# A change to a kernel

A Trainium2 kernel in raw Bass. Each change is traced through the code before it is run; then its result is given, and at the end why.

## The inputs

From the reference program:

~~~python
D_MODEL = 1024
BATCH = 1
SEQ = 2048
DEPTH = 1
DEC_BATCH = 8
DEC_SEQ = 4
PAST_LEN = 4096
PAGE_SIZE = 128
HEAD_DIM = 64
D_ATT = D_MODEL // 2
N_HEADS = D_ATT // HEAD_DIM
N_KV_HEADS = 2
IDX_HEADS = 4
IDX_DIM = 64
TOPK_MAX = 256
Q_BLOCK = 128
N_BUCKETS = 32
MAX_DISTANCE = 128
D_SSD = D_MODEL - D_ATT
SSD_HEAD_DIM = 64
SSD_HEADS = D_SSD // SSD_HEAD_DIM
SSD_GROUPS = 2
D_STATE = 64
CONV_W = 4
CONV_DIM = D_SSD + 2 * SSD_GROUPS * D_STATE
SSD_CHUNK = 128
N_EXPERT_GROUPS = 4
EXPERTS_PER_GROUP = 8
N_EXPERTS = N_EXPERT_GROUPS * EXPERTS_PER_GROUP
TOP_K_INNER = 2
D_EXPERT = D_MODEL // 2
ROW_BLOCK = 128
EPS = 1e-6
SPLIT_SIZES = (D_ATT, N_KV_HEADS * HEAD_DIM, N_KV_HEADS * HEAD_DIM, IDX_HEADS * IDX_DIM, IDX_DIM, IDX_HEADS, D_SSD, CONV_DIM, SSD_HEADS)
IN_DIM = D_ATT + 4 * N_KV_HEADS * HEAD_DIM // 2 + IDX_HEADS * IDX_DIM + IDX_DIM + IDX_HEADS + D_SSD + CONV_DIM + SSD_HEADS
kernel_name = 'hymba_dsa_ssd_hier_moe_step'
~~~

The reference program's inputs, by name, type and shape:

~~~text
x_prompt: float32 [1, 2048, 1024]
x_sample: float32 [8, 4, 1024]
cache_k: float32 [1, 320, 128, 2, 64]
cache_v: float32 [1, 320, 128, 2, 64]
cache_kidx: float32 [1, 320, 128, 64]
state_conv: float32 [1, 8, 3, 768]
state_ssm: float32 [1, 8, 8, 64, 64]
page_table: int32 [8, 32]
rel_bias: float32 [32, 8]
norm1_w: float32 [1, 1024]
w_in: float32 [1, 1024, 2380]
conv_w: float32 [1, 4, 768]
conv_b: float32 [1, 768]
dt_bias: float32 [1, 8]
a_log: float32 [1, 8]
d_skip: float32 [1, 8]
ssd_norm_w: float32 [1, 512]
w_out: float32 [1, 1024, 1024]
norm2_w: float32 [1, 1024]
w_router_group: float32 [1, 1024, 4]
b_router_group: float32 [1, 4]
w_router_expert: float32 [1, 1024, 32]
b_router_expert: float32 [1, 32]
w_gate: float32 [1, 32, 1024, 512]
w_up: float32 [1, 32, 1024, 512]
w_down: float32 [1, 32, 512, 1024]
norm_f_w: float32 [1024]
~~~

## The kernel

This version passes the check below. Parts that the changes do not touch are left out, as marked.

~~~python
from contextlib import ExitStack
import numpy as np
import concourse.bass as bass
from concourse import mybir
F32 = mybir.dt.float32
I32 = mybir.dt.int32
U32 = mybir.dt.uint32
BF16 = mybir.dt.bfloat16
ALU = mybir.AluOpType
ACT = mybir.ActivationFunctionType
AX = mybir.AxisListType
ds = bass.ds
P = 128
D = 1024
KD = D // P
SEQ = 2048
DEC_B, DEC_T = 8, 4
DEC = DEC_B * DEC_T
TOK = SEQ + DEC
# ... lines 20 to 24 left out
HD = 64
HEADS, KVH, IDXH = 8, 2, 4
TOPK = 256
SSD_H, SSD_G, STATE = 8, 2, 64
CONV_DIM = 768
CT = CONV_DIM // P
XBC0, Z0, DT0 = 1604, 1092, 2372
IN_DIM = 2380
NEXP = 32
# ... lines 34 to 38 left out
BR = 64
MAXBLK = 98
GROUP = 4
GW = GROUP * P
NG = TILES // GROUP
BUCKETS = 32
BITS = 31
FREE = 2
# ... lines 47 to 55 left out
def constants():
# ... lines 57 to 63 left out
    same = d[:, None] // DEC_T == d[None, :] // DEC_T
# ... lines 65 to 95 left out
    cols, at = {}, 0
# ... lines 97 to 104 left out
ROWK = 8
PER = P * ROWK // PAGE
MG = NPAGE // PER
PSEG = PAST // MG
SEG = PSEG + DEC_T
def picks():
# ... lines 111 to 123 left out
    cols, at = {}, 0
# ... lines 125 to 128 left out
PICK, PK = picks()
SHIFTS = np.arange(BITS - 1, -1, -1)
BITROW = np.ascontiguousarray(np.broadcast_to(np.concatenate([1 << SHIFTS, [0], SHIFTS, [0]]).astype(np.int32), (P, 2 * (BITS + 1))))
class Alloc:
    def __init__(self, nc, stage):
        self.nc, self.stage, self.ctx, self.sems = nc, stage, ExitStack(), []
# ... lines 135 to 145 left out
    def sem(self, name):
        sem = self.nc.alloc_semaphore(name=f"{self.stage}_{name}")
        self.sems.append(sem)
        return sem
    def block(self):
        return self.ctx.enter_context(self.nc.Block())
def bc(ap, shape):
    return ap.to_broadcast(list(shape))
# ... lines 154 to 156 left out
def load_down(sp, io, buf, e, sem):
    sp.dma_start(buf[:], io["w_down"][0, e].rearrange("(k p) f -> p k f", p=P)).then_inc(sem, 16)
def project(nc, io, keep):
    with Alloc(nc, "pj") as a:
        w = a.sb("w", [P, KD, IN_DIM])
        x = a.sb("x", [P, GROUP, D])
        junk = keep["xs"][:, 0:D]
        xT = a.sb("xT", [P, KD, GW])
        stage = a.sb("stage", [P, 2, GW])
        qis = a.sb("qis", [P, 2, GW])
        xst = a.sb("xst", [P, 2, 3 + GW])
        halo = a.sb("halo", [P, CT, 3])
        act = a.sb("act", [P, 2, GW])
        rows = a.sb("rows", [P, GROUP, P])
        zst = a.sb("zst", [P, 2, 512])
        n1 = a.sb("n1", [P, KD])
        cw = a.sb("cw", [P, CT, 5])
        ssq = a.sb("ssq", [P, GROUP])
        ms = a.sb("ms", [P, GROUP])
        rstd = a.sb("rstd", [P, GROUP])
# ... lines 177 to 184 stand in the diff
        ub, xb, cand, took = (a.sb(n, [P, GROUP], I32) for n in ("ub", "xb", "cand", "took"))
        lo16, hi16 = a.sb("lo16", [P, SHARE], I32), a.sb("hi16", [P, SHARE], I32)
        cnt, lim, need, low = (a.sb(n, [P, GROUP]) for n in ("cnt", "lim", "need", "low"))
        zero = a.sb("zero", [P, 1])
        rb, rb31 = a.sb("rb", [BUCKETS, HEADS]), a.sb("rb31", [BUCKETS, HEADS])
        rl = U[:, 0:IDXH * 512].rearrange("p (h n) -> p h n", h=IDXH)
        hits = [U[:, n * (MASKN // 2):(n + 1) * (MASKN // 2)].bitcast(BF16) for n in range(GROUP)]
        eq, cum = U[:, 0:MASKN], U[:, MASKN:2 * MASKN]
        vec = U[:, 0:HEADS * 384].rearrange("p (h c) -> p h c", c=384)
        rbb = sc[0:BUCKETS, 0:HEADS * P].rearrange("p (h c) -> p h c", c=P)
        tp = [a.ps(f"tp{n}") for n in range(2)]
# ... lines 196 to 217 stand in the diff
            return at, at + BESIDE[g][m]
        def steps_rows(g, s):
            at = sum(BESIDE[g]) + sum(ROWS[g][0:s])
# ... lines 221 to 226 stand in the diff
        def row_of(h, s):
            at = sum(keys(h, j) for j in range(s))
            return sc[:, at:at + keys(h, s)]
        def blocks_before(h, s, kc):
            return GROUP * sum(range(1, h + 1)) + s * (h + 1) + kc
        def width(h, s, kc):
            return GW if kc < h else P * (s + 1)
# ... lines 234 to 238 left out
        def _(sp):
            for s in range(GROUP):
                sp.dma_start(x[:, s, :], xp[0, s * P:(s + 1) * P, :]).then_inc(x_in[s], 16)
            sp.dma_start(rb[:], io["rel_bias"]).then_inc(par_in, 16)
# ... lines 243 to 249 stand in the diff
            sp.dma_start(bits_i[:], io["bitrow"]).then_inc(bits_in, 16)
            for k in range(KD):
                sp.dma_start(w[:, k, Z0:IN_DIM], io["w_in"][0, k * P:(k + 1) * P, Z0:IN_DIM]).then_inc(w_b, 16)
# ... lines 253 to 255 left out
            def store_masks(h):
                for s in range(GROUP):
                    sp.wait_ge(mask_ok, GROUP * h + s + 1)
                    sp.dma_start(io["mask"][GROUP * h + s][:, 0:keys(h, s)], row_of(h, s)).then_inc(mask_st, 16)
            for g in range(NG):
# ... lines 261 to 271 left out
                t0 = g * GW
                for m in range(4):
                    sp.wait_ge(cm_free, FREE + use_chunk(g, m) + 1)
                    sp.dma_start(io["qT"][m][:, t0:t0 + GW], stage[:, m % 2, :]).then_inc(st_out[m % 2], 16)
                if g + 1 == NG:
                    sp.wait_ge(cm_free, FREE + use_chunk(g, 6) + 1)
                    for m in range(2):
                        sp.dma_start(io["qiT"][m][:, t0:t0 + GW], qis[:, m, :]).then_inc(qi_st, 16)
                for m in range(CT):
                    sp.wait_ge(silud, CT * g + m + 1)
                    sp.dma_start(io["xactT"][m, :, t0:t0 + GW], act[:, m % 2, :]).then_inc(act_out[m % 2], 16)
                for s in range(GROUP):
                    n = g * GROUP + s
                    r0 = n * P
                    sp.wait_ge(rw_free, FREE + n + 1)
                    sp.dma_start(io["k_prompt"].rearrange("l b t g d -> (l b t) (g d)")[r0:r0 + P, :], rows[:, s, :]).then_inc(row_out_st[s], 16)
                    sp.dma_start(io["v_prompt"].rearrange("l b t g d -> (l b t) (g d)")[r0:r0 + P, :], keep["V"][:, n, :]).then_inc(row_out_st[s], 16)
                    sp.dma_start(io["kidx_prompt"].rearrange("l b t d -> (l b t) d")[r0:r0 + P, :], kid[:, s, :]).then_inc(row_out_st[s], 16)
                    sp.wait_ge(z_free, FREE + n + 1)
                    sp.dma_start(io["z"][r0:r0 + P, :], zst[:, s % 2, :]).then_inc(z_out[s % 2], 16)
# ... lines 292 to 306 stand in the diff
                sp.wait_ge(act_out[i], 16 * CT // 2 * NG)
                sp.wait_ge(z_out[i], 16 * 2 * NG)
            for s in range(GROUP):
                sp.wait_ge(row_out_st[s], 48 * NG)
            sp.wait_ge(qi_st, 32)
# ... lines 312 to 314 left out
        def _(pool):
            pool.memset(half[:], -0.5)
            pool.memset(halo[:], 0.0).then_inc(powd, 1)
# ... lines 318 to 324 left out
            def conv(g, m):
                n = CT // 2 * g + m // 2
                here, dst = xst[:, m % 2, :], act[:, m % 2, :]
# ... lines 328 to 336 left out
                for j in range(1, 4):
                    pool.tensor_scalar(tap[:], here[:, j:j + GW], cw[:, m, j:j + 1], None, ALU.mult)
                    pool.drain()
                    ins = pool.tensor_tensor(dst, dst, tap[:], ALU.add)
# ... lines 341 to 352 left out
        def _(v):
# ... lines 354 to 356 left out
            v.wait_ge(par_in, 16 * 3)
            v.tensor_tensor(rb[:], rb[:], rb31[:], ALU.subtract)
            v.drain()
            v.tensor_copy(rbb, bc(rb[:].unsqueeze(2), [BUCKETS, HEADS, P])).then_inc(rb_ok, 1)
            v.sem_inc(xt_ready, FREE)
            v.sem_inc(rw_free, FREE)
# ... lines 363 to 365 left out
            def turned_out(g, parts, subs):
                for s in range(subs):
                    for hf in range(2):
                        v.wait_ge(turned, 2 * (g * GROUP + s) + hf + 1)
# ... lines 370 to 381 stand in the diff
                v.tensor_copy(here[:, 0:3], halo[:, m, :])
                v.wait_ge(cm_free, FREE + use_chunk(g, 8 + m) + 1)
                v.drain()
# ... lines 385 to 391 stand in the diff
                    v.wait_ge(row_out_st[s], 48 * (n // GROUP))
                src = rw[s % 2]
                v.tensor_copy(rows[0:parts, s, :], src[0:parts, 0:128])
                v.tensor_copy(keep["V"][0:parts, n, :], src[0:parts, 128:256])
# ... lines 396 to 406 stand in the diff
                    wd = width(h, s, kc)
                    dst = row[:, GW * kc:GW * kc + wd]
                    v.drain()
                    if kc == h:
                        if s:
                            v.memset(dst[:, 0:P * s], 0.0)
                        v.tensor_scalar(dst[:, P * s:wd], keep["before"], LOW, None, ALU.mult)
                    for hd in range(IDXH):
                        weight = keep["widx"][:, GROUP * h + s, hd:hd + 1]
                        v.drain()
                        v.wait_ge(relu_ok, IDXH * blocks_before(h, s, kc) + hd + 1)
                        if kc < h and hd == 0:
# ... lines 419 to 439 left out
            def steps(h, k0, k1):
                for k in range(k0, k1):
                    v.scalar_tensor_tensor(cand[:], ub[:], bits_i[:, k:k + 1], xb[:], ALU.bitwise_or, ALU.bitwise_xor)
                    v.drain().then_inc(cand_ok, 1)
                    count(h, by_vector(h), ALU.is_lt)
                    v.drain()
                    v.wait_ge(acnt_ok, BITS * h + k + 1)
                    v.tensor_tensor(took[:], cnt[:], lim[:], ALU.is_le)
                    v.drain()
                    shift = bits_i[:, BITS + 1 + k:BITS + 2 + k]
                    v.scalar_tensor_tensor(ub[:], took[:], shift, ub[:], ALU.logical_shift_left, ALU.bitwise_or)
                    v.drain()
            def masks(h):
                mine = slice(by_scalar(h)[0], GROUP)
                part = slice(0, GROUP - mine.start)
                v.tensor_tensor(cand[:], ub[:], xb[:], ALU.bitwise_xor)
                v.drain()
                count(h, by_scalar(h), ALU.is_gt)
                v.drain()
                v.tensor_scalar(took[:, mine], cnt[:, mine], float(TOPK), None, ALU.is_ge)
                v.tensor_scalar(lo16[:, part], ub[:, mine], 0xFFFF, None, ALU.bitwise_and)
                v.tensor_scalar(hi16[:, part], ub[:, mine], 16, None, ALU.logical_shift_right)
                v.drain()
                v.tensor_tensor(lo16[:, part], lo16[:, part], took[:, mine], ALU.add)
                v.drain()
                v.tensor_scalar(took[:, mine], lo16[:, part], 16, None, ALU.logical_shift_right)
                v.tensor_scalar(lo16[:, part], lo16[:, part], 0xFFFF, None, ALU.bitwise_and)
                v.drain()
                v.tensor_tensor(hi16[:, part], hi16[:, part], took[:, mine], ALU.add)
                v.drain()
                v.tensor_scalar(hi16[:, part], hi16[:, part], 16, None, ALU.logical_shift_left)
                v.drain()
                v.tensor_tensor(ub[:, mine], hi16[:, part], lo16[:, part], ALU.bitwise_or)
                v.drain()
                v.tensor_tensor(cand[:, mine], ub[:, mine], xb[:, mine], ALU.bitwise_xor)
                if h == 0:
                    v.memset(cand[:, 0:TOPK // P].bitcast(F32), -3.0e38)
                v.drain()
                count(h, range(GROUP), ALU.is_gt)
                v.tensor_scalar(low[:], cand[:].bitcast(F32), 0.5 * LOW, None, ALU.max)
                v.drain()
                v.tensor_scalar(need[:], cnt[:], -1.0, float(TOPK), ALU.mult, ALU.add)
                v.drain()
                for s in range(GROUP):
                    n = keys(h, s)
                    drop_mask(v, row_of(h, s), cand[:, s:s + 1].bitcast(F32), need[:, s:s + 1], low[:, s:s + 1],
                              eq[:, 0:n], cum[:, 0:n], bc(zero[:], [P, n])).then_inc(mask_ok, 1)
            means(0, P, GROUP)
            turned_out(0, P, GROUP)
            for h in range(HEADS):
                v.wait_ge(vec_ok, h + 1)
                v.tensor_copy(vec[:, h, :], zp[h % 2][:, 0:384]).then_inc(vec_cp, 1)
            v.wait_ge(bits_in, 16 * 6)
            for g in range(NG):
# ... lines 494 to 499 stand in the diff
                        index_scores(h, s)
                    sign(h)
                for m in range(14):
                    if g:
# ... lines 504 to 537 stand in the diff
            act_e.wait_ge(normed, 1)
            act_e.sem_inc(cm_free, FREE)
            act_e.sem_inc(z_free, FREE)
            def squares(g, parts, subs):
                for s in range(subs):
                    act_e.drain()
                    act_e.wait_ge(x_in[s], 16 * g + 16)
# ... lines 545 to 570 stand in the diff
                        act_e.wait_ge(conved_p if m % 2 else conved_v, q // 2)
# ... lines 572 to 582 stand in the diff
                if n >= 2:
                    act_e.wait_ge(z_out[s % 2], 16 * (n // 2))
                act_e.activation(zst[:, s % 2, :], zp[s % 2][:], ACT.Copy).then_inc(z_free, 1)
            def positive(h, s, kc):
                b = blocks_before(h, s, kc)
                for hd in range(IDXH):
                    act_e.wait_ge(idx_ok, IDXH * b + hd + 1)
                    if b:
                        act_e.wait_ge(sc_ok, IDXH * (b - 1) + hd + 1)
                    bank = (rw if hd < 2 else zp)[hd % 2]
                    act_e.activation(rl[:, hd, 0:width(h, s, kc)], bank[:, 0:width(h, s, kc)], ACT.Relu).then_inc(relu_ok, 1)
            def steps(h, k0, k1):
                for k in range(k0, k1):
                    act_e.wait_ge(cand_ok, BITS * h + k + 1)
                    for s in by_scalar(h):
                        act_e.activation(hits[s][:, 0:keys(h, s)], row_of(h, s), ACT.Sign, bias=cand[:, s:s + 1].bitcast(F32),
                                         scale=-1.0, accum_out=cnt[:, s:s + 1])
                    act_e.drain().then_inc(acnt_ok, 1)
            squares(0, P, GROUP)
            for g in range(NG):
# ... lines 603 to 616 stand in the diff
                    if g:
                        steps(h, *steps_beside(g, m))
                silu(g, CT - 2)
                silu(g, CT - 1)
                if g + 1 < NG:
                    squares(g + 1, P, GROUP)
                for s in range(GROUP):
                    z_copy(g * GROUP + s, s)
                    if g:
                        steps(h, *steps_rows(g, s))
# ... lines 627 to 642 stand in the diff
            ident = keep["ident"]
            def turn(n, s, parts):
                pe.wait_ge(normed, n + 2)
                for hf in range(2):
                    pe.wait_ge(xt_ready, 2 * n + hf + 1)
                    for k in range(4):
                        mm = pe.transpose(tp[hf][:, k * P:k * P + parts], x[0:parts, s, (4 * hf + k) * P:(4 * hf + k + 1) * P],
                                          ident[0:parts, 0:parts])
                    mm.then_inc(turned, 1)
            def chan_cols(m):
# ... lines 653 to 656 left out
                return ({4: 512, 5: 768, 6: 768 + P}.get(m, XBC0 + (m - 8) * P),), P
            def chunk(g, m, width_, k0=0, k1=KD):
                u = use_chunk(g, m)
                starts, cols = chan_cols(m)
                if k0 == 0:
                    pe.wait_ge(cm_free, u + 1)
                for k in range(k0, k1):
                    for n, c0 in enumerate(starts):
                        mm = pe.matmul(cm[u % 2][cols * n:cols * n + cols, 0:width_], w[:, k, c0:c0 + cols], xT[:, k, 0:width_],
                                       start=(k == 0), stop=(k == KD - 1))
                if k1 == KD:
                    mm.then_inc(cm_done, 1)
            def index_products(h, s, kc):
                wd = width(h, s, kc)
                b = blocks_before(h, s, kc)
                for h0 in (0, 2):
                    if b:
                        pe.wait_ge(relu_ok, IDXH * (b - 1) + h0 + 2)
                    for hd in (h0, h0 + 1):
                        hs = slice(HD * (hd % 2), HD * (hd % 2) + HD)
                        bank = (rw if hd < 2 else zp)[hd % 2]
                        pe.matmul(bank[:, 0:wd], qis[hs, hd // 2, P * s:P * s + P], keep["kiT"][hs, GW * kc:GW * kc + wd],
                                  start=True, stop=True).then_inc(idx_ok, 1)
            def token_major(n, s, parts):
                pe.wait_ge(rw_free, n + 1)
                for c0, c1, o in ((512, 768, 0), (1024, Z0, 256), (DT0, IN_DIM, 324)):
                    for k in range(KD):
                        mm = pe.matmul(rw[s % 2][0:parts, o:o + c1 - c0], xT[:, k, s * P:s * P + parts], w[:, k, c0:c1],
                                       start=(k == 0), stop=(k == KD - 1))
                mm.then_inc(rw_done, 1)
                pe.wait_ge(z_free, n + 1)
# ... lines 688 to 698 stand in the diff
                    pe.wait_ge(vec_cp, h - 1)
                pe.matmul(zp[h % 2][:, 0:384], rbb[:, h, :], keep["bucket_prompt"][0:BUCKETS, :], start=True, stop=True).then_inc(vec_ok, 1)
                if h == 1:
                    for s in range(GROUP):
                        turn(s, s, P)
            for g in range(NG):
# ... lines 705 to 707 left out
                pe.wait_ge(xt_ready, (g + 1) * (2 * GROUP) + FREE)
                if g:
                    pe.wait_ge(rw_free, FREE + GROUP * g)
# ... lines 711 to 716 stand in the diff
                    blocks = blocks_beside(g, m)
                    chunk(g, CHUNKS[m], GW, 0, KD // 2)
# ... lines 719 to 725 stand in the diff
                    pe.wait_ge(relu_ok, IDXH * blocks_before(g, 0, 0))
# ... lines 727 to 748 stand in the diff
        H2 = SSD_H // SSD_G
        ones = a.sb("ones", [P, P])
        after = a.sb("after", [P, P])
# ... lines 752 to 771 left out
        xw = a.sb("xw", [P, SSD_H, HD])
        xD = a.sb("xD", [P, SSD_H, HD])
        brow = a.sb("brow", [P, P])
        dec = a.sb("dec", [P, SSD_H, P])
# ... lines 776 to 781 left out
        S = a.sb("S", [P, H2, HD])
# ... lines 783 to 785 left out
        par_in, xa_in, z_in = a.sem("par_in"), [a.sem(f"xa_in{n}") for n in range(2)], [a.sem(f"z_in{n}") for n in range(2)]
# ... lines 787 to 869 left out
        def _(v):
# ... lines 871 to 873 left out
            v.tensor_copy(ident_b[:], keep["ident"])
# ... lines 875 to 877 left out
            v.tensor_tensor(vv[:], keep["dtr"][:], bc(dtb[:].unsqueeze(1), full), ALU.add)
# ... lines 879 to 908 left out
            def scale(c):
# ... lines 910 to 916 left out
            def chunk(j, b, more):
                c = 2 * j + b
                per = lambda t: bc(t[:, ds(c, 1), :].squeeze(1).unsqueeze(2), hd)
                v.wait_ge(brow_ok, c + 1)
                for n in range(2):
                    v.wait_ge(dec_ok, 2 * c + n + 1)
                    g3 = bc(pb[:, P + n * P:2 * P + n * P].unsqueeze(1), [P, 4, P])
                    v.tensor_tensor(dec[:, 4 * n:4 * n + 4, :], dec[:, 4 * n:4 * n + 4, :], g3, ALU.mult).then_inc(w_ok, 1)
                v.wait_ge(yo_ok, c + 1)
                v.tensor_tensor(y[:], pyo[:].rearrange("p (h d) -> p h d", d=HD), per(eacs), ALU.mult)
                for g in range(2):
                    gs = slice(HD * g, HD * g + HD)
                    v.tensor_tensor(S[gs], S[gs], bc(cdec[gs, ds(c, 1), H2 * g:H2 * g + H2].squeeze(1).unsqueeze(2), [HD, H2, HD]), ALU.mult)
                v.drain()
                v.tensor_tensor(y[:], y[:], xD[:], ALU.add)
                v.wait_ge(st_ok, c + 2)
                v.tensor_tensor(S[:], S[:], pst[:, 0:256].rearrange("p (h d) -> p h d", d=HD), ALU.add).then_inc(s_new, 1)
                v.drain()
                v.wait_ge(yd_ok, c + 2)
                v.tensor_tensor(y[:], y[:], pyd[:].rearrange("p (h d) -> p h d", d=HD), ALU.add)
                v.drain()
                v.wait_ge(silu_ok, c + 1)
                v.tensor_tensor(y[:], y[:], zc[:, b, :].rearrange("p (h d) -> p h d", d=HD), ALU.mult).then_inc(y_raw, 1)
                if more:
                    scale(c + 1)
                v.wait_ge(sq_ok, 2 * c + 2)
                v.tensor_scalar(ms[:], ssq[:], 1.0 / 256, EPS, ALU.mult, ALU.add).then_inc(ms_ok, 1)
                v.wait_ge(pow_ok, c + 1)
                v.wait_ge(y_stored, c + 1)
                for g in range(2):
                    ins = v.scalar_tensor_tensor(yo_sb[:, b, 256 * g:256 * g + 256], y[:, 4 * g:4 * g + 4, :].rearrange("p h d -> p (h d)"),
                                                 rstd[:, g:g + 1], normw[:, 256 * g:256 * g + 256], ALU.mult, ALU.mult)
                ins.then_inc(y_ok, 1)
                v.drain()
# ... lines 951 to 957 left out
        def _(pe):
            ident = keep["ident"]
# ... lines 960 to 1013 left out
def ssd_sample(nc, io, keep):
    with Alloc(nc, "sd") as a:
# ... lines 1016 to 1021 left out
        S = a.sb("S", [P, B8, 256])
# ... lines 1023 to 1028 left out
        dec = a.sb("dec", [R, SSD_H, R])
        cdec = a.sb("cdec", [P, B8, SSD_H])
        acs, rest, wend, eacs = (a.sb(n, [R, SSD_H]) for n in ("acs", "rest", "wend", "eacs"))
        xdt, xw, xD, y = (a.sb(n, [R, SSD_H, HD]) for n in ("xdt", "xw", "xD", "y"))
# ... lines 1033 to 1035 left out
        par_in, raw_in, prep_v, smalls, sums, rows_ok, seg_ok, s_turned, s_copied, exps, segexp, scaled, w_ok, yo_ok, yd_ok, st_ok, s_new, y_raw, sq_ok, ms_ok, pow_ok, y_ok, o_turned, o_copied, stored = (
            a.sem(n) for n in ("par_in", "raw_in", "prep_v", "smalls", "sums", "rows_ok", "seg_ok", "s_turned", "s_copied", "exps", "segexp",
                               "scaled", "w_ok", "yo_ok", "yd_ok", "st_ok", "s_new", "y_raw", "sq_ok", "ms_ok", "pow_ok", "y_ok", "o_turned",
                               "o_copied", "stored"))
        block = a.block()
        cd = keep["dec"]
        upto, same, nafter, inb = cd[0:R, 0:R], cd[0:R, R:2 * R], cd[0:R, 2 * R:3 * R], cd[0:R, 3 * R:3 * R + B8]
        dt, dA = keep["dt"][0:R, TILES, :], keep["dA"][0:R, TILES, :]
        xd = keep["xactd"]
# ... lines 1045 to 1086 left out
        def _(v):
# ... lines 1088 to 1124 left out
            for n in range(4):
                ins = v.tensor_tensor(S[:, 2 * n:2 * n + 2, :], S[:, 2 * n:2 * n + 2, :], tb[n][:].rearrange("p (b q) -> p b q", q=256), ALU.add)
# ... lines 1127 to 1132 left out
            v.tensor_tensor(y[:], y[:], keep["zd"][:].rearrange("p (h d) -> p h d", d=HD), ALU.mult).then_inc(y_raw, 1)
# ... lines 1134 to 1136 left out
            for g in range(2):
                ins = v.scalar_tensor_tensor(yo[:, 256 * g:256 * g + 256], y[:, 4 * g:4 * g + 4, :].rearrange("p h d -> p (h d)"),
# ... lines 1139 to 1141 left out
        def _(pe):
            ident = keep["ident"]
# ... lines 1144 to 1189 left out
PSEG = PAST // 4
SEG = PSEG + DEC_T
def score_sample(nc, io, keep):
    with Alloc(nc, "ss") as a:
        B, T = DEC_B, DEC_T
# ... lines 1195 to 1198 left out
        kid = a.sb("kid", [P, B, MG, ROWK * HD])
# ... lines 1200 to 1246 left out
            v.tensor_scalar(idx[:].rearrange("p b m -> p (b m)"), pts[:], float(PAGE // ROWK), pick[:, PK["row"][0]:PK["row"][1]], ALU.mult, ALU.add).then_inc(sm["idx_ok"], 1)
# ... lines 1248 to 1254 left out
                    v.tensor_copy(qib[HD * half:HD * half + HD, :, T * h:T * h + T], keep["qiTd"][hs, h // 2, :].rearrange("p (b t) -> p b t", t=T))
# ... lines 1256 to 1274 left out
        def _(pe):
            ident = keep["ident"]
            def shift(b):
                at = PK["shift"][0] + T * (B - 1 - b)
# ... lines 1279 to 1352 left out
def attend_prompt(nc, io, keep):
    with Alloc(nc, "ap") as a:
# ... lines 1355 to 1363 left out
        L = a.sb("L", [P, 2, 2, SEQ])
        PT = a.sb("PT", [P, 2, SEQ])
        zero = a.sb("zero", [P, 1])
        last = a.sb("last", [P, 2, 2, 512])
# ... lines 1368 to 1372 left out
        R = a.sb("R", [P, 512])
# ... lines 1374 to 1384 left out
        par_in, bias_in, relu_ok, sc_ok, near_ok, masked = (a.sem(n) for n in ("par_in", "bias_in", "relu_ok", "sc_ok", "near_ok", "masked"))
# ... lines 1386 to 1396 left out
        def row_of(s):
            at = sum(keys(j) for j in range(s))
# ... lines 1399 to 1401 left out
        def pieces(i):
            n = P * (i + 1)
            first = n % 512 or 512
            return [(0, first)] + [(o, 512) for o in range(first, n, 512)]
        def blocks(i):
            n = P * (i + 1)
            return [(o, min(512, n - o)) for o in range(0, n, 512)]
        def index_block(n):
            s, kc = n // NG, n % NG
# ... lines 1411 to 1460 left out
        def _(pool):
# ... lines 1462 to 1488 left out
            def scale(i):
# ... lines 1490 to 1513 left out
        def _(s_):
# ... lines 1515 to 1522 left out
            def count(step):
                s_.wait_ge(cand_ok, step + 1)
                for i in range(MINE, GROUP):
                    s_.activation(hits[i][:, 0:keys(i)], row_of(i), ACT.Sign, bias=cand[:, i:i + 1].bitcast(F32),
                                  scale=-1.0, accum_out=cnt[:, i:i + 1])
# ... lines 1528 to 1573 left out
                    v.tensor_scalar(dst[:, P * s:w], keep["before"], LOW, None, ALU.mult)
# ... lines 1575 to 1790 left out
def attend_sample(nc, io, keep):
    with Alloc(nc, "as") as a:
        B, T = DEC_B, DEC_T
        R = HEADS * T
        K = a.sb("K", [P, 2, MG, ROWK * P])
        V = a.sb("V", [P, 2, MG, ROWK * P])
        KT = a.sb("KT", [P, PAST])
        L = a.sb("L", [P, SEG])
# ... lines 1799 to 1924 left out
                    v.tensor_copy(qbd[gs, :, g, c, :], keep["qTd"][gs, c, :].rearrange("p (b t) -> p b t", t=T))
# ... lines 1926 to 1979 left out
            def masks(b):
                if b:
                    pe.wait_ge(sm["exp_ok"], b)
                    pe.wait_ge(sm["o_ok"], b)
                for i in range(2):
                    pe.matmul(SB[:, i, :], msel[:, b, :], x[:, 512 * i:512 * i + 512], start=True, stop=False)
                pe.matmul(M[:, 0:T], msel[:, b, :], x[:, PSEG:SEG], start=True, stop=False)
# ... lines 1987 to 2078 left out
        tp = [a.ps(f"tp{n}") for n in range(2)]
# ... lines 2080 to 2281 left out
            v.tensor_copy(keep["blocks"][0:1, 1:NEXP + 1], incl[0:1, :])
# ... lines 2283 to 2345 left out
        rows = a.sb("rows", [P, MAXBLK + 1], I32)
        cur = a.sb("cur", [P, 1], I32)
        xg = a.sb("xg", [P, D // 2])
        xT = a.sb("xT", [P, 4, 2, BR])
# ... lines 2350 to 2354 left out
        tp, pgu, ph, py = a.ps("tp"), a.ps("pgu"), a.ps("ph"), a.ps("py")
# ... lines 2356 to 2518 left out
        par_in, mixed, sq_ok, ms_ok, pow_ok, o_ok = (a.sem(n) for n in ("par_in", "mixed", "sq_ok", "ms_ok", "pow_ok", "o_ok"))
# ... lines 2520 to 2602 left out
def trunk_step(nc, io, stages=99):
# ... lines 2604 to 2607 left out
    io["blocks"] = nc.dram_tensor("blocks", (1, NEXP + 1), I32).ap()
    with Alloc(nc, "keep") as a:
        keep = {
            "const": a.sb("const", [P, CONST.shape[1]]),
            "kT": a.sb("kT", [P, TOK]), "kiT": a.sb("kiT", [P, TOK]), "V": a.sb("V", [P, TILES + 1, P]),
            "widx": a.sb("widx", [P, TILES + 1, IDXH]), "dtr": a.sb("dtr", [P, TILES + 1, SSD_H]),
            "xactd": a.sb("xactd", [P, CT, DEC]), "qTd": a.sb("qTd", [P, 4, DEC]), "qiTd": a.sb("qiTd", [P, 2, DEC]),
            "zd": a.sb("zd", [DEC, 512]), "dt": a.sb("dt", [P, TILES + 1, SSD_H]), "dA": a.sb("dA", [P, TILES + 1, SSD_H]),
# ... lines 2616 to 2622 left out
        for k, (c0, c1) in CCOL.items():
# ... lines 2624 to 2657 left out
    io, arrays = {}, {}
# ... lines 2659 to 2661 left out
        io[name] = nc.dram_tensor(f"in_{name}", arr.shape, _mybir.dt.from_np(arr.dtype), kind="ExternalInput").ap()
    for name, arr in (("const", CONST), ("pick", PICK), ("bitrow", BITROW)):
        arrays[f"in_{name}"] = arr
        io[name] = nc.dram_tensor(f"in_{name}", arr.shape, _mybir.dt.from_np(arr.dtype), kind="ExternalInput").ap()
    for name, shape in OUTPUTS:
        io[name] = nc.dram_tensor(f"out_{name}", shape, _mybir.dt.float32, kind="ExternalOutput").ap()
# ... lines 2668 to 2670 left out
~~~

## The check

Each version is built for the chip and then run in the instruction-level simulator with its race detector on. The run must end, and the outputs must be finite and agree with the reference within bounds. A version can fail by a data race, a semaphore race, a deadlock, NaN or inf, wrong values, a read of memory that it has not written, or a refusal by the build. The simulator fills memory that was never written with NaN and refuses most reads of bytes that still belong to an earlier tile. The race detector takes semaphore waits and drains, with what follows from them, as order. Queue order serves between TensorE's matmuls and transposes, except in the row-tile case below; on another engine it does not order a compute instruction's write after an earlier compute instruction's read, whatever the distance. It also counts as data races, when nothing orders them, two engines on one PSUM bank and 32-partition quadrant, reads included; two matmuls from different row tiles of one tiling mode into one bank and quadrant; and two Pool instructions in which different Q7 cores both read or both write the same 16 partitions, the cores being counted from each operand's start partition. A wait on an engine's compute instruction covers its earlier compute instructions. Most reads of SBUF or PSUM bytes last written under another tensor's name are refused, padding included.

## Change 1, to the kernel above

~~~diff
--- before.py
+++ after.py
@@ -177,8 +177,9 @@
         half = a.sb("half", [P, GROUP])
         kid = a.sb("kid", [P, GROUP, HD])
         tap = a.sb("tap", [P, GW])
-        xdec = tap[:, 0:CT * 7 * DEC_B].rearrange("p (m n) -> p m n", m=CT)
-        xtail, ctail, scst = x[0:DEC, 2, 0:CONV_DIM], x[0:3, 1, 0:CONV_DIM], x[0:3 * DEC_B, 3, 0:CONV_DIM]
+        xdec = tap[:, 0:CT * 7 * DEC_B].rearrange("p (m b j) -> p m b j", m=CT, j=7)
+        dk, ctail, scst = x[:, 2, 0:CONV_DIM], x[0:3 * CT, 1, 0:P], x[0:3 * DEC_B, 3, 0:CONV_DIM]
+        dprod = x[:, 1, 2 * P:2 * P + CT * DEC].rearrange("p (m b t) -> p m b t", m=CT, t=DEC_T)
         sc = a.sb("sc", [P, MASKW])
         U = a.sb("U", [P, 2 * MASKN])
         bits_i = a.sb("bits_i", [P, 2 * (BITS + 1)], I32)
@@ -196,22 +197,22 @@
         cm = [a.ps(f"cm{n}") for n in range(2)]
         rw = [a.ps(f"rw{n}") for n in range(2)]
         zp = [a.ps(f"zp{n}") for n in range(2)]
-        w_a, w_b, par_in, sc_in, bits_in = (a.sem(n) for n in ("w_a", "w_b", "par_in", "sc_in", "bits_in"))
+        w_q, w_a, w_b, par_in, sc_in, bits_in = (a.sem(n) for n in ("w_q", "w_a", "w_b", "par_in", "sc_in", "bits_in"))
         x_in = [a.sem(f"x_in{s}") for s in range(GROUP)]
         names = ("sq", "mean", "powd", "normed", "turned", "xt_ready", "cm_done", "cm_free", "conved_v", "conved_p", "silud", "rw_done", "rw_free",
-                 "z_done", "z_free", "st_turned", "st_copied", "raw_done", "raw_free", "last_out", "qi_st")
+                 "z_done", "z_free", "st_turned", "st_copied", "d_done", "d_copied", "d_turned", "d_act", "d_conv", "tail_t", "tail_ok", "last_out", "qi_st")
         (sq, mean, powd, normed, turned, xt_ready, cm_done, cm_free, conved_v, conved_p, silud, rw_done, rw_free,
-         z_done, z_free, st_turned, st_copied, raw_done, raw_free, last_out, qi_st) = (a.sem(n) for n in names)
+         z_done, z_free, st_turned, st_copied, d_done, d_copied, d_turned, d_act, d_conv, tail_t, tail_ok, last_out, qi_st) = (a.sem(n) for n in names)
         st_out, act_out, z_out = ([a.sem(f"{n}{i}") for i in range(2)] for n in ("st_out", "act_out", "z_out"))
         row_out_st = [a.sem(f"row_st{s}") for s in range(GROUP)]
         rb_ok, vec_ok, vec_cp, skew_w, idx_ok, relu_ok = (a.sem(n) for n in ("rb_ok", "vec_ok", "vec_cp", "skew_w", "idx_ok", "relu_ok"))
         sc_ok, cand_ok, acnt_ok, mask_ok, mask_st = (a.sem(n) for n in ("sc_ok", "cand_ok", "acnt_ok", "mask_ok", "mask_st"))
         block = a.block()
         xp, xs = io["x_prompt"], io["x_sample"]
-        CHUNKS = (0, 1, 2, 3, 4, 7, 5, 6, 8, 9, 10, 11, 12, 13)
+        CHUNKS = (0, 1, 2, 3, 4, 7, 8, 5, 6, 9, 10, 11, 12, 13)
         def use_chunk(g, m):
             return 14 * g + CHUNKS.index(m)
-        BESIDE = {1: [0, 0] + [3] * 10 + [1, 0], 2: [0] * 4 + [2] * 10, 3: [0] * 6 + [2, 1] * 4}
+        BESIDE = {1: [0, 0] + [3] * 10 + [1, 0], 2: [0] * 4 + [2] * 10, 3: [0] * 7 + [2, 1, 2, 2, 1, 2, 2]}
         ROWS = {1: [0, 0, 0, 0], 2: [4, 4, 3, 0], 3: [3, 3, 3, 3]}
         def steps_beside(g, m):
             at = sum(BESIDE[g][0:m])
@@ -221,6 +222,8 @@
             return at, at + ROWS[g][s]
         def blocks_beside(g, m):
             every = [(s, kc) for s in range(GROUP) for kc in range(g)]
+            if g + 1 == NG:
+                return every[3 * (m - 3):3 * (m - 3) + 3] if m >= 3 else []
             return every[2 * m:2 * m + 2]
         def keys(h, s):
             return GW * h + P * (s + 1)
@@ -243,7 +246,9 @@
             sp.dma_start(rb31[:], io["rel_bias"][BUCKETS - 1:BUCKETS, :].to_broadcast([BUCKETS, HEADS])).then_inc(par_in, 16)
             sp.dma_start(n1[:], io["norm1_w"][0].rearrange("(k p) -> p k", p=P), allow_slow_non_contiguous=True).then_inc(par_in, 16)
             for k in range(KD):
-                sp.dma_start(w[:, k, 0:Z0], io["w_in"][0, k * P:(k + 1) * P, 0:Z0]).then_inc(w_a, 16)
+                sp.dma_start(w[:, k, 0:512], io["w_in"][0, k * P:(k + 1) * P, 0:512]).then_inc(w_q, 16)
+            for k in range(KD):
+                sp.dma_start(w[:, k, 512:Z0], io["w_in"][0, k * P:(k + 1) * P, 512:Z0]).then_inc(w_a, 16)
             for j in range(4):
                 sp.dma_start(cw[:, :, j], io["conv_w"][0, j].rearrange("(m p) -> p m", p=P), allow_slow_non_contiguous=True).then_inc(bits_in, 16)
             sp.dma_start(cw[:, :, 4], io["conv_b"][0].rearrange("(m p) -> p m", p=P), allow_slow_non_contiguous=True).then_inc(bits_in, 16)
@@ -292,15 +297,14 @@
                 if g == 1:
                     store_masks(0)
             n = NG * GROUP
-            sp.wait_ge(rw_free, FREE + n + 1)
-            sp.dma_start(io["k_sample"].rearrange("l b t g d -> (l b t) (g d)"), rows[0:DEC, 0, :]).then_inc(last_out, 16)
-            sp.dma_start(io["v_sample"].rearrange("l b t g d -> (l b t) (g d)"), keep["V"][0:DEC, n, :]).then_inc(last_out, 16)
-            sp.dma_start(io["kidx_sample"].rearrange("l b t d -> (l b t) d"), kid[0:DEC, 0, :]).then_inc(last_out, 16)
-            sp.wait_ge(raw_free, 2)
-            sp.dma_start(io["conv_prompt"][0, 0], ctail).then_inc(last_out, 16)
-            sp.wait_ge(raw_free, 4)
+            sp.wait_ge(tail_ok, 1)
+            sp.dma_start(io["conv_prompt"][0, 0].rearrange("j (m c) -> m j c", m=CT), ctail).then_inc(last_out, 16)
+            sp.wait_ge(d_copied, 5)
+            sp.dma_start(io["k_sample"].rearrange("l b t g d -> (l b t) (g d)"), dk[DEC:2 * DEC, 0:P]).then_inc(last_out, 16)
+            sp.dma_start(io["v_sample"].rearrange("l b t g d -> (l b t) (g d)"), dk[DEC:2 * DEC, P:2 * P]).then_inc(last_out, 16)
+            sp.dma_start(io["kidx_sample"].rearrange("l b t d -> (l b t) d"), dk[DEC:2 * DEC, 512:512 + HD]).then_inc(last_out, 16)
             for b in range(DEC_B):
-                sp.dma_start(io["conv_sample"][0, b], xtail[b * DEC_T + 1:(b + 1) * DEC_T, :]).then_inc(last_out, 16)
+                sp.dma_start(io["conv_sample"][0, b], dk[3 * DEC + b * DEC_T + 1:3 * DEC + (b + 1) * DEC_T, :]).then_inc(last_out, 16)
             sp.wait_ge(last_out, 16 * (4 + DEC_B))
             for i in range(2):
                 sp.wait_ge(st_out[i], 16 * 2 * NG)
@@ -370,12 +374,6 @@
                         v.tensor_tensor(xT[:, 4 * hf:4 * hf + 4, s * P:s * P + parts],
                                         tp[hf][:].rearrange("p (k t) -> p k t", t=P)[:, :, 0:parts],
                                         bc(n1[:, 4 * hf:4 * hf + 4].unsqueeze(2), [P, 4, parts]), ALU.mult).then_inc(xt_ready, 1)
-            def taps(m, src, dst):
-                v.tensor_scalar(dst, src(0), cw[:, m, 0:1], cw[:, m, 4:5], ALU.mult, ALU.add)
-                for j in range(1, 4):
-                    v.drain()
-                    ins = v.scalar_tensor_tensor(dst, src(j), cw[:, m, j:j + 1], dst, ALU.mult, ALU.add)
-                ins.then_inc(conved_v, 1)
             def conv(g, m):
                 n = CT // 2 * g + m // 2
                 here = xst[:, m % 2, :]
@@ -385,7 +383,12 @@
                 v.tensor_copy(halo[:, m, :], here[:, GW:GW + 3])
                 if n:
                     v.wait_ge(act_out[m % 2], 16 * n)
-                taps(m, lambda j: here[:, j:j + GW], act[:, m % 2, :])
+                dst = act[:, m % 2, :]
+                v.tensor_scalar(dst, here[:, 0:GW], cw[:, m, 0:1], cw[:, m, 4:5], ALU.mult, ALU.add)
+                for j in range(1, 4):
+                    v.drain()
+                    ins = v.scalar_tensor_tensor(dst, here[:, j:j + GW], cw[:, m, j:j + 1], dst, ALU.mult, ALU.add)
+                ins.then_inc(conved_v, 1)
             def row_out(n, s, parts):
                 v.wait_ge(rw_done, n + 1)
                 if n >= GROUP:
@@ -396,11 +399,6 @@
                 v.tensor_copy(kid[0:parts, s, :], src[0:parts, 256:320])
                 v.tensor_scalar(keep["widx"][0:parts, n, :], src[0:parts, 320:324], 0.0625, None, ALU.mult)
                 v.tensor_copy(keep["dtr"][0:parts, n, :], src[0:parts, 324:332]).then_inc(rw_free, 1)
-            def raw_out(n):
-                v.wait_ge(raw_done, n + 1)
-                dst = ctail if n < 2 else xtail
-                rws = 3 if n < 2 else DEC
-                v.tensor_copy(dst[:, (n % 2) * 384:(n % 2) * 384 + 384], zp[n % 2][0:rws, 0:384]).then_inc(raw_free, 1)
             def index_scores(h, s):
                 row = row_of(h, s)
                 for kc in range(h + 1):
@@ -494,6 +492,8 @@
                 h = g - 1
                 if g:
                     turned_out(g, P, GROUP)
+                    if g == 3:
+                        masks(h - 1)
                     if h:
                         v.wait_ge(mask_st, 16 * GROUP * h)
                     for s in range(GROUP):
@@ -504,34 +504,53 @@
                         steps(h, *steps_beside(g, m))
                     if m in (9, 11, 13):
                         conv(g, m - 9)
+                if g == 1:
+                    masks(h)
                 if g + 1 < NG:
                     means(g + 1, P, (g + 2) * GROUP)
                 for s in range(GROUP):
-                    if g == 1 and s == 0:
-                        masks(h)
                     row_out(g * GROUP + s, s, P)
                     if g:
                         steps(h, *steps_rows(g, s))
-                if g == 2:
-                    masks(h)
-            raw_out(0)
-            raw_out(1)
-            xw = xdec.rearrange("p m (b j) -> p m b j", j=7)
-            for m in range(CT):
-                v.wait_ge(st_turned, m + 1)
-                v.tensor_copy(xw[:, m, :, 0:3], zp[m % 2][:, 0:24].rearrange("p (b j) -> p b j", j=3)).then_inc(st_copied, 1)
+            v.wait_ge(conved_p, CT // 2 * NG)
+            v.wait_ge(tail_t, 1)
+            v.tensor_copy(ctail, cm[0][0:3 * CT, 0:P]).then_inc(tail_ok, 1)
+            v.wait_ge(st_turned, 1)
+            v.tensor_copy(xdec[:, :, :, 0:3], cm[1][:, 0:CT * 3 * DEC_B].rearrange("p (m b j) -> p m b j", m=CT, j=3)).then_inc(st_copied, 1)
             means(NG, DEC, NG * GROUP + 1)
             last = sum(BESIDE[NG - 1]) + sum(ROWS[NG - 1])
             steps(NG - 2, last, last + 2)
             turned_out(NG, DEC, 1)
-            steps(NG - 2, last + 2, BITS)
-            for m in range(CT):
-                v.wait_ge(cm_free, FREE + use_chunk(NG, 8 + m) + 1)
-                v.drain()
-                taps(m, lambda j: xw[:, m, :, j:j + DEC_T], keep["xactd"][:, m, :].rearrange("p (b t) -> p b t", t=DEC_T))
-            row_out(NG * GROUP, 0, DEC)
-            raw_out(2)
-            raw_out(3)
+            steps(NG - 2, last + 2, last + 4)
+            n = NG * GROUP
+            v.wait_ge(d_done, 1)
+            v.tensor_copy(dk[DEC:2 * DEC, 0:512], rw[0][DEC:2 * DEC, :])
+            v.tensor_copy(dk[3 * DEC:P, 0:512], rw[0][3 * DEC:P, :]).then_inc(d_copied, 1)
+            v.wait_ge(d_done, 2)
+            v.tensor_copy(keep["V"][0:DEC, n, :], rw[0][DEC:2 * DEC, P:2 * P])
+            v.tensor_scalar(keep["widx"][0:DEC, n, :], rw[1][DEC:2 * DEC, HD:HD + IDXH], 0.0625, None, ALU.mult)
+            v.tensor_copy(keep["dtr"][0:DEC, n, :], rw[1][2 * DEC:3 * DEC, 0:SSD_H])
+            v.tensor_copy(dk[3 * DEC:P, 512:CONV_DIM], rw[1][3 * DEC:P, 0:256]).then_inc(d_copied, 1)
+            v.tensor_copy(dk[DEC:2 * DEC, 512:512 + HD], rw[1][DEC:2 * DEC, 0:HD])
+            v.tensor_copy(dk[DEC:2 * DEC, 512 + HD:512 + 2 * HD], rw[1][DEC:2 * DEC, 0:HD])
+            v.drain().then_inc(d_copied, 1)
+            v.wait_ge(d_turned, 2)
+            v.tensor_copy(xdec[:, :, :, 3:7], zp[1][:, 0:CT * DEC].rearrange("p (m b t) -> p m b t", m=CT, t=DEC_T))
+            v.drain()
+            xd = keep["xactd"][:].rearrange("p m (b t) -> p m b t", t=DEC_T)
+            each = [P, CT, DEC_B, DEC_T]
+            def tap_of(j):
+                return bc(cw[:, :, j:j + 1].unsqueeze(3), each)
+            v.tensor_tensor(xd, xdec[:, :, :, 0:DEC_T], tap_of(0), ALU.mult)
+            v.drain()
+            v.tensor_tensor(xd, xd, tap_of(4), ALU.add)
+            for j in range(1, 4):
+                v.drain()
+                v.tensor_tensor(dprod, xdec[:, :, :, j:j + DEC_T], tap_of(j), ALU.mult)
+                v.drain()
+                v.tensor_tensor(xd, xd, dprod, ALU.add)
+            v.drain().then_inc(d_conv, 1)
+            steps(NG - 2, last + 4, BITS)
             masks(NG - 2)
         @block.scalar
         def _(act_e):
@@ -545,26 +564,21 @@
                     act_e.activation(junk[0:parts, :], x[0:parts, s, :], ACT.Square, accum_out=ssq[0:parts, s:s + 1]).then_inc(sq, 1)
             def evac(g, m):
                 u = use_chunk(g, m)
-                dec = g == NG
-                width_ = DEC if dec else GW
-                t0 = SEQ if dec else GW * g
+                t0 = GW * g
                 act_e.wait_ge(cm_done, u + 1)
-                src = cm[u % 2][:, 0:width_]
+                src = cm[u % 2][:]
                 scale = 1.0
                 if m < 4:
                     scale = HD ** -0.5
-                    dst = keep["qTd"][:, m, :] if dec else stage[:, m % 2, :]
-                    if not dec and 2 * g + m // 2:
+                    dst = stage[:, m % 2, :]
+                    if 2 * g + m // 2:
                         act_e.wait_ge(st_out[m % 2], 16 * (2 * g + m // 2))
                 elif m == 4:
-                    dst = keep["kT"][:, t0:t0 + width_]
+                    dst = keep["kT"][:, t0:t0 + GW]
                 elif m < 7:
-                    dst = keep["qiTd"][:, m - 5, :] if dec else qis[:, m - 5, :]
+                    dst = qis[:, m - 5, :]
                 elif m == 7:
-                    dst = keep["kiT"][:, t0:t0 + width_]
-                elif dec:
-                    dst = xdec[:, m - 8, :].rearrange("p (b j) -> p b j", j=7)[:, :, 3:7]
-                    src = src.rearrange("p (b t) -> p b t", t=DEC_T)
+                    dst = keep["kiT"][:, t0:t0 + GW]
                 else:
                     q = CT * g + m - 8
                     if q >= 2:
@@ -572,11 +586,8 @@
                     dst = xst[:, m % 2, 3:3 + GW]
                 act_e.activation(dst, src, ACT.Copy, scale=scale).then_inc(cm_free, 1)
             def silu(g, m):
-                if g == NG:
-                    act_e.wait_ge(conved_v, CT // 2 * NG + m + 1)
-                else:
-                    act_e.wait_ge(conved_p if m % 2 else conved_v, CT // 2 * g + m // 2 + 1)
-                buf = keep["xactd"][:, m, :] if g == NG else act[:, m % 2, :]
+                act_e.wait_ge(conved_p if m % 2 else conved_v, CT // 2 * g + m // 2 + 1)
+                buf = act[:, m % 2, :]
                 act_e.activation(buf, buf, ACT.Silu).then_inc(silud, 1)
             def z_copy(n, s):
                 act_e.wait_ge(z_done, n + 1)
@@ -603,14 +614,14 @@
                 h = g - 1
                 if g == 1:
                     act_e.wait_ge(skew_w, 16 * HEADS)
-                if h > 0:
-                    act_e.wait_ge(mask_ok, GROUP * h)
                 for m in range(14):
                     blocks = blocks_beside(g, m)
+                    if h > 0 and (0, 0) in blocks:
+                        act_e.wait_ge(mask_ok, GROUP * h)
                     for s, kc in blocks[0:1]:
                         positive(h, s, kc)
                     evac(g, CHUNKS[m])
-                    for s, kc in blocks[1:2]:
+                    for s, kc in blocks[1:]:
                         positive(h, s, kc)
                     if m >= 10:
                         silu(g, m - 10)
@@ -627,16 +638,20 @@
             squares(NG, DEC, 1)
             last = sum(BESIDE[NG - 1]) + sum(ROWS[NG - 1])
             steps(NG - 2, last, last + 2)
-            for m in CHUNKS[0:8]:
-                evac(NG, m)
-            act_e.wait_ge(st_copied, CT)
-            for m in range(CT):
-                evac(NG, 8 + m)
-            steps(NG - 2, last + 2, BITS)
-            for m in range(CT):
-                silu(NG, m)
-            act_e.wait_ge(z_done, NG * GROUP + 1)
-            act_e.activation(keep["zd"][:], zp[0][0:DEC, :], ACT.Copy).then_inc(z_free, 1)
+            steps(NG - 2, last + 2, last + 4)
+            n = NG * GROUP
+            act_e.wait_ge(d_done, 1)
+            act_e.activation(dk[0:DEC, 0:512].rearrange("p (m g d) -> p g m d", g=2, d=HD), rw[0][0:DEC, :].rearrange("p (g m d) -> p g m d", g=2, d=HD), ACT.Copy,
+                             scale=HD ** -0.5).then_inc(d_copied, 1)
+            act_e.activation(keep["zd"][:], rw[0][2 * DEC:3 * DEC, :], ACT.Copy).then_inc(d_copied, 1)
+            act_e.wait_ge(d_turned, 1)
+            act_e.activation(keep["qTd"][:], zp[0][:, 0:4 * DEC].rearrange("p (m t) -> p m t", t=DEC), ACT.Copy)
+            act_e.activation(keep["kT"][:, SEQ:TOK], tp[1][:, 0:DEC], ACT.Copy)
+            act_e.activation(keep["qiTd"][:], tp[1][:, DEC:3 * DEC].rearrange("p (m t) -> p m t", t=DEC), ACT.Copy)
+            act_e.activation(keep["kiT"][:, SEQ:TOK], tp[1][:, 3 * DEC:4 * DEC], ACT.Copy).then_inc(d_act, 1)
+            act_e.wait_ge(d_conv, 1)
+            act_e.activation(keep["xactd"][:], keep["xactd"][:], ACT.Silu).then_inc(d_act, 1)
+            steps(NG - 2, last + 4, BITS)
         @block.tensor
         def _(pe):
             pe.wait_ge(keep["const_in"], keep["const_n"])
@@ -688,11 +703,6 @@
                 for k in range(KD):
                     mm = pe.matmul(zp[s % 2][0:parts, :], xT[:, k, s * P:s * P + parts], w[:, k, Z0:XBC0], start=(k == 0), stop=(k == KD - 1))
                 mm.then_inc(z_done, 1)
-            def raw_xbc(n, t0, t1):
-                for k in range(KD):
-                    c = XBC0 + (n % 2) * 384
-                    mm = pe.matmul(zp[n % 2][0:t1 - t0, 0:384], xT[:, k, t0:t1], w[:, k, c:c + 384], start=(k == 0), stop=(k == KD - 1))
-                mm.then_inc(raw_done, 1)
             pe.wait_ge(rb_ok, 1)
             for h in range(HEADS):
                 if h >= 2:
@@ -711,6 +721,8 @@
                     pe.wait_ge(z_free, FREE + GROUP * g)
                 for m in range(14):
                     if g == 0 and m == 0:
+                        pe.wait_ge(w_q, 16 * KD)
+                    if g == 0 and m == 4:
                         pe.wait_ge(w_a, 16 * KD)
                     if g == 0 and m == 8:
                         pe.wait_ge(w_b, 16 * KD)
@@ -719,7 +731,7 @@
                     for s, kc in blocks[0:1]:
                         index_products(g - 1, s, kc)
                     chunk(g, CHUNKS[m], GW, KD // 2, KD)
-                    for s, kc in blocks[1:2]:
+                    for s, kc in blocks[1:]:
                         index_products(g - 1, s, kc)
                 pe.wait_ge(vec_cp, HEADS)
                 if g:
@@ -727,22 +739,36 @@
                 for s in range(GROUP):
                     token_major(g * GROUP + s, s, P)
             n = NG * GROUP
-            pe.wait_ge(z_free, FREE + n)
-            raw_xbc(0, GW - 3, GW)
-            raw_xbc(1, GW - 3, GW)
+            pe.wait_ge(cm_free, FREE + 14 * NG)
+            pe.wait_ge(conved_v, CT // 2 * NG)
+            pe.wait_ge(conved_p, CT // 2 * NG)
+            pe.transpose(cm[0][0:3 * CT, 0:P], halo[:].rearrange("p m j -> p (m j)"), ident).then_inc(tail_t, 1)
             pe.wait_ge(sc_in, 16)
             for m in range(CT):
-                pe.wait_ge(raw_free, m + 1) if m < 2 else pe.wait_ge(st_copied, m - 1)
-                pe.transpose(zp[m % 2][:, 0:3 * DEC_B], scst[:, m * P:(m + 1) * P], ident[0:3 * DEC_B, 0:3 * DEC_B]).then_inc(st_turned, 1)
+                mm = pe.transpose(cm[1][:, 3 * DEC_B * m:3 * DEC_B * (m + 1)], scst[:, m * P:(m + 1) * P], ident[0:3 * DEC_B, 0:3 * DEC_B])
+            mm.then_inc(st_turned, 1)
             turn(n, 0, DEC)
             pe.wait_ge(xt_ready, 2 * n + 2 + FREE)
-            for m in CHUNKS:
-                chunk(NG, m, DEC)
-            pe.wait_ge(st_copied, CT)
-            token_major(n, 0, DEC)
-            pe.wait_ge(z_free, FREE + n + 1)
-            raw_xbc(2, 0, DEC)
-            raw_xbc(3, 0, DEC)
+            pe.wait_ge(rw_free, FREE + n)
+            pe.wait_ge(z_free, FREE + n)
+            for bank, runs in ((0, ((0, 512), (512, 1024), (Z0, XBC0), (XBC0, XBC0 + 512))), (1, ((1024, Z0), (DT0, IN_DIM), (XBC0 + 512, DT0)))):
+                first = 4 - len(runs)
+                for k in range(KD):
+                    for t, (c0, c1) in enumerate(runs, first):
+                        mm = pe.matmul(rw[bank][DEC * t:DEC * t + DEC, 0:c1 - c0], xT[:, k, 0:DEC], w[:, k, c0:c1], start=(k == 0), stop=(k == KD - 1))
+                mm.then_inc(d_done, 1)
+            pe.wait_ge(d_copied, 5)
+            def turn_sample(out, at, t, c):
+                q = slice(DEC * t, DEC * t + DEC)
+                return pe.transpose(out[:, DEC * at:DEC * at + DEC], dk[q, c:c + P], ident[q, q])
+            for m in range(4):
+                turn_sample(zp[0], m, 0, P * m)
+            for i, c in enumerate((0, 256, 384, 512)):
+                mm = turn_sample(tp[1], i, 1, c)
+            mm.then_inc(d_turned, 1)
+            for m in range(CT):
+                mm = turn_sample(zp[1], m, 3, P * m)
+            mm.then_inc(d_turned, 1)
 def ssd_prompt(nc, io, keep):
     with Alloc(nc, "sp") as a:
         NC = TILES
~~~

### Trace

1. Hunks in order.
- Allocation: `xdec` becomes a 4-D view of `tap`. `xtail` goes, `dk = x[:, 2, 0:768]` and `dprod` (in `x` slot 1) are new, and `ctail` becomes `x[0:18, 1, 0:128]`.
- Semaphores: `w_q`, `d_done`, `d_copied`, `d_turned`, `d_act`, `d_conv`, `tail_t` and `tail_ok` are added; `raw_done` and `raw_free` go.
- `CHUNKS` becomes `(0,1,2,3,4,7,8,5,6,9,...,13)`. `BESIDE[3]` and the last group's `blocks_beside` change.
- SP: the `w` load of `0:Z0` is split into `0:512` on `w_q` and `512:Z0` on `w_a`. The tail stores read `ctail` and `dk`.
- Vector: `taps` is inlined, `raw_out` removed, `masks` moved, and the decode tail rewritten.
- Scalar: the decode branches leave `evac` and `silu`, the `mask_ok` wait moves beside block (0,0), and the decode tail is new.
- Tensor: waits on `w_q` at position 0 and `w_a` at position 4; decode products go in four column strips into `rw[0]` and `rw[1]`, then transposes of `dk`.

2. Blocks and steps. For g = 3 `every` has 4*3 = 12 blocks; `every[3*(m-3):...]` takes 3 at each of m = 3, 4, 5, 6 and is empty after. `BESIDE[3]` is 7 zeros and 2+1+2+2+1+2+2 = 12. `ROWS[3]` adds 12, so `last` = 24, then 26, 28 and `BITS` = 31. Vector and scalar both run 24..26, 26..28 and 28..31. The counts agree.

3. Can `positive` overwrite `U` while `masks(1)` uses it in g = 3? (0,0) is first met at m = 3, where scalar waits `mask_ok >= 8`; the eighth increment is the last `drop_mask` of `masks(1)`. For g = 2, (0,0) is at m = 0 with `mask_ok >= 4`. That wait covers both groups.

4. Conv positions. Vector calls `conv(g, m - 9)` at loop positions 9, 11 and 13, for channel chunks 8, 10 and 12. Their positions in `CHUNKS` are 6, 10 and 12. `use_chunk(g, 8 + m)` uses the new index, so the `cm_free` waits follow the reorder.

5. Store positions. `use_chunk(g, 6)` is now 14g+8, and the `qis` store waits on `cm_free` by that index. The parity `cm[u % 2]` comes from the same function in `chunk` and `evac`, so bank and wait move together.

6. Weight loads against the reorder. Columns: `w_q` covers 0..512, `w_a` covers 512..1092, `w_b` covers Z0 = 1092 to 2380. In the first pass, g = 0:
- positions 0 to 3: chunks 0..3, q columns below 512, after `pe.wait_ge(w_q, 16 * KD)`, 128.
- position 4: chunk 4, starting at 512, after `w_a` reaches 128.
- position 5: chunk 7, which `chan_cols` places in an unprinted line; the index keys lie at 1024..1088, within `w_a`.
- position 6: chunk 8. `chan_cols(8)` gives `XBC0 + (8 - 8) * P` = 1604, 128 columns wide, so PE reads `w[:, k, 1604:1732]`. These bytes come only from `sp.dma_start(w[:, k, Z0:IN_DIM], ...).then_inc(w_b, 16)`.
- positions 7, 8: chunks 5 and 6. `if g == 0 and m == 8: pe.wait_ge(w_b, 16 * KD)` stands at position 8, two positions after chunk 8.

7. Does another wait cover the `w_b` loads at position 6? `chunk` waits `cm_free >= 7`; with `FREE` = 2 that needs five evacuations by scalar, which themselves wait on `cm_done`. `xt_ready` comes from vector through `turned` and the mean chain. `vec_cp` and `rb_ok` rest on `par_in`; vector waits `bits_in >= 96`. None rests on `w_b`. The `w_q` and `w_a` waits concern earlier DMAs; the Trainium skill's page on DMA engines states that two DMAs are not ordered by sharing a queue, and the completion semaphore of the DMA itself is what a reader needs. These waits are on earlier DMAs anyway, so they say nothing of later ones. Unprinted lines 705-707 open the group loop in PE; the printed wait at m == 8 is the only visible one on `w_b`. In the old order chunk 8 sat at position 8, exactly under that wait. The read of 1604..1732 at position 6 is therefore unordered with eight DMA writes.

8. Is it a race on every schedule? Nothing orders the write before the read, so a detector based on order flags it even when the bytes have landed. If they have not landed, the same read would be a read of memory that has not been written; that depends on timing.

9. Decode products. `rw[0]` takes M = 32 at partitions 0, 32, 64, 96, with K = 128 each, so there is one row tile and four quadrants. By the PSUM page of the Trainium skill, `first_mm` clears bank by quadrant, so four interleaved groups keep their sums. Widths are 512 in `rw[0]`, and 68, 8 and 256 in `rw[1]`.

10. Readers of `rw[0]`: vector takes partitions 32..64 and 96..128, scalar 0..32 and 64..96, all different quadrants. `d_done` 2 guards `rw[1]`. `d_copied` gets 2 from scalar and 3 from vector, 5 in all, as PE and SP wait.

11. Transposes: `zp[0]` takes only t = 0, `tp[1]` only t = 1, `zp[1]` only t = 3, one row tile per bank. `dk[32:64, 512:640]` is written in two halves before `d_copied` 5. Scalar reads `zp[0]` and `tp[1]` after `d_turned` 1, while PE writes `zp[1]`: different banks.

12. Tail: `tap` is reused as `xdec` after `conved_p >= 12`, and the Pool's last tap read is covered. `halo` is transposed after both `conved_v` and `conved_p` are 12. The `ctail` store pairs an 18x128 source with a (6,3,128) destination; element order agrees, and whether the builder takes unequal ranks is not settled by the printed lines.

13. Weighing: the chunk 8 read of `w[:, k, 1604:1732]` before the `w_b` wait is unordered on every schedule and is met in the first group, before any decode code. A read of unwritten weights is the timing-dependent face of the same fault. The rank mismatch at the `ctail` store is a lesser risk of a build refusal. The forecast is a data race on `w`.

Verdict before the run: it fails with a data race (chance of passing: 4 in 100).

### Result

The version passed the check. It also gave the right result on a Trainium2 chip.

## Why change 1 passed

A near version failed with a data race:

~~~text
PsumBankConflict: PSUM bank conflict (core 0): PE WRITE(pj_zp0) and the earlier PE WRITE(pj_zp0) both use PSUM bank 6, partitions 0-31, and nothing orders them: the earlier instruction is PE instruction #1427 and engine PE is only synchronized with PE instructions through #1423. PSUM collision: two Tensor Engine matmuls from different row tiles (stationary operands at SBUF partitions 0 and 32, tiling mode 32x128) write the same PSUM bank quadrant (partitions 0-127 and 0-127) without ordering. The PE array runs different row tiles of one tiling mode concurrently; on trn2 this is NRT error 1004 (PSUM_COLLISION) at 4 or more fp32 columns per matmul and silently wrong sums at 1-2 columns.
[cut]
~~~

From that version to this one:

~~~diff
--- before.py
+++ after.py
@@ -647,7 +647,7 @@
             act_e.wait_ge(d_turned, 1)
             act_e.activation(keep["qTd"][:], zp[0][:, 0:4 * DEC].rearrange("p (m t) -> p m t", t=DEC), ACT.Copy)
-            act_e.activation(keep["kT"][:, SEQ:TOK], zp[0][:, 4 * DEC:5 * DEC], ACT.Copy)
-            act_e.activation(keep["qiTd"][:], zp[0][:, 5 * DEC:7 * DEC].rearrange("p (m t) -> p m t", t=DEC), ACT.Copy)
-            act_e.activation(keep["kiT"][:, SEQ:TOK], zp[0][:, 7 * DEC:8 * DEC], ACT.Copy).then_inc(d_act, 1)
+            act_e.activation(keep["kT"][:, SEQ:TOK], tp[1][:, 0:DEC], ACT.Copy)
+            act_e.activation(keep["qiTd"][:], tp[1][:, DEC:3 * DEC].rearrange("p (m t) -> p m t", t=DEC), ACT.Copy)
+            act_e.activation(keep["kiT"][:, SEQ:TOK], tp[1][:, 3 * DEC:4 * DEC], ACT.Copy).then_inc(d_act, 1)
             act_e.wait_ge(d_conv, 1)
             act_e.activation(keep["xactd"][:], keep["xactd"][:], ACT.Silu).then_inc(d_act, 1)
@@ -762,6 +762,8 @@
                 q = slice(DEC * t, DEC * t + DEC)
                 return pe.transpose(out[:, DEC * at:DEC * at + DEC], dk[q, c:c + P], ident[q, q])
-            for i, (t, c) in enumerate([(0, P * m) for m in range(4)] + [(1, 0), (1, 256), (1, 384), (1, 512)]):
-                mm = turn_sample(zp[0], i, t, c)
+            for m in range(4):
+                turn_sample(zp[0], m, 0, P * m)
+            for i, c in enumerate((0, 256, 384, 512)):
+                mm = turn_sample(tp[1], i, 1, c)
             mm.then_inc(d_turned, 1)
             for m in range(CT):
~~~

The place most easily broken is the set of sample transposes. `dk[q, c:c + P]` takes its row tile from `DEC * t`: partition 0 for t = 0, partition 32 for t = 1. The near version sent both kinds into `zp[0]`, and its message names exactly that: stationary operands at partitions 0 and 32, tiling mode 32x128, both writing `pj_zp0`, bank 6, unordered. The rule is in the message and on the skill's PSUM page: two row tiles of one tiling mode may not write one bank and quadrant at once, and queue order does not separate them.

Here `turn_sample(zp[0], m, 0, P * m)` keeps t = 0 in `zp[0]`, `turn_sample(tp[1], i, 1, c)` puts t = 1 in `tp[1]`, and t = 3 goes to `zp[1]`. Scalar reads from the matching banks. The last `turned_out` emptied `tp[1]` before PE passed `xt_ready >= 2 * n + 2 + FREE`.

The early read of `w` for chunk 8 also held. Likely order: its `cm_free >= 7` needs five evacuations, and that of chunk 2 waits `st_out[0] >= 16`, a store SP issues after the `w_b` loads. The skill's DMA page makes each semaphore increment land after all earlier writes of its SDMA engine; both DMAs span 128 partitions, so 16 engines. No run isolates this.

The trace in hindsight. The forecast was wrong. Step 7 went wrong: it said the five evacuations "themselves wait on `cm_done`" and stopped there. It did not run `evac(0, 2)`, where `2 * g + m // 2` is 1 and the printed line `act_e.wait_ge(st_out[m % 2], 16 * (2 * g + m // 2))` waits for a store that SP issues after the `w_b` loads. It also cited only that a shared queue does not order DMAs, leaving out the page's strongly ordered increment, which covers earlier writes of the same SDMA engine. Step 8's claim of a race on every schedule rested on that gap, and so did step 13. The wait at position 8 does come after chunk 8's read at position 6; that part stands. Step 11 correctly separated the row tiles by bank, which is the real risk shown by the near run. Step 12's doubt about the ranks of the `ctail` store was unfounded: the version built and passed.

To carry over. When transposes from different start partitions are packed together, give each row tile its own PSUM bank. When a read moves ahead of its load's own wait, follow every wait in the chain, DMA completions included, before calling it unordered.
